# A change to a kernel

A Trainium2 kernel in Tile. Each change is traced through the code before it is run; then its result is given, and at the end why.

## The inputs

From the reference program:

~~~python
D_MODEL = 1024
BATCH = 1
SEQ = 512
DEPTH = 2
DEC_BATCH = 8
DEC_SEQ = 1
PAST_LEN = 1024
PAGE_SIZE = 128
D_FF = 2816
CONV_CH = D_MODEL // 2
CONV_A_WIDTH = 31
LRU_CH = D_MODEL // 2
LRU_BLOCKS = 8
LRU_BLOCK = LRU_CH // LRU_BLOCKS
CONV_B_WIDTH = 4
LRU_C = 8.0
ATT_HEADS = 8
ATT_HD = 64
ATT_VD = 2 * ATT_HD
N_MEM = 256
XATT_HEADS = 4
XATT_HD = D_MODEL // XATT_HEADS
Q_BLOCK = 128
N_EVEN = (DEPTH + 1) // 2
N_ODD = DEPTH // 2
EPS = 1e-6
NEG_INF = -1e30
kernel_name = 'hybrid_conformer_rglru_diffattn_step'
~~~

The reference program's inputs, by name, type and shape:

~~~text
x_prompt: float32 [1, 512, 1024]
x_sample: float32 [8, 1, 1024]
state_conv_a: float32 [1, 8, 30, 512]
state_conv_b: float32 [1, 8, 3, 512]
state_lru: float32 [1, 8, 512]
cache_k: float32 [1, 80, 128, 8, 128]
cache_v: float32 [1, 80, 128, 8, 128]
cache_mem_k: float32 [2, 8, 256, 4, 256]
cache_mem_v: float32 [2, 8, 256, 4, 256]
page_table: int32 [8, 8]
mem_prompt: float32 [1, 256, 1024]
ffn1_g: float32 [2, 1024]
ffn1_w_in: float32 [2, 1024, 5632]
ffn1_w_out: float32 [2, 2816, 1024]
mix_g: float32 [2, 1024]
even_w_in: float32 [1, 1024, 2048]
conv_a_w: float32 [1, 31, 512]
conv_a_b: float32 [1, 512]
conv_a_ln_g: float32 [1, 512]
conv_a_ln_b: float32 [1, 512]
conv_b_w: float32 [1, 4, 512]
conv_b_b: float32 [1, 512]
lru_w_a: float32 [1, 8, 64, 64]
lru_b_a: float32 [1, 512]
lru_w_x: float32 [1, 8, 64, 64]
lru_b_x: float32 [1, 512]
lru_lambda: float32 [1, 512]
even_w_out: float32 [1, 1024, 1024]
attn_w_in: float32 [1, 1024, 3072]
lam_q1: float32 [1, 64]
lam_k1: float32 [1, 64]
lam_q2: float32 [1, 64]
lam_k2: float32 [1, 64]
attn_subln_g: float32 [1, 128]
attn_w_out: float32 [1, 1024, 1024]
xattn_g: float32 [2, 1024]
xattn_w_q: float32 [2, 1024, 1024]
xattn_w_kv: float32 [2, 1024, 2048]
xattn_w_out: float32 [2, 1024, 1024]
ffn2_g: float32 [2, 1024]
ffn2_w_in: float32 [2, 1024, 5632]
ffn2_w_out: float32 [2, 2816, 1024]
final_g: float32 [1024]
~~~

## The kernel

This version passes the check below. Parts that the changes do not touch are left out, as marked.

~~~python
import math
from contextlib import ExitStack
import concourse.bass as bass
import concourse.tile as tile
from concourse import mybir
from concourse.masks import make_identity
F32 = mybir.dt.float32
R32 = mybir.dt.float32r
BF16 = mybir.dt.bfloat16
I32 = mybir.dt.int32
AF = mybir.ActivationFunctionType
OP = mybir.AluOpType
AX = mybir.AxisListType
P = 128
D = 1024
KT = 8
T = 512
NS = 8
TT = T + NS
# ... lines 20 to 43 left out
def halves(ap, n):
    return ap.rearrange("p (s n) -> p s n", s=2, n=n)
class Weights:
# ... lines 47 to 53 left out
        t = self.raw_pool.tile([P, KT, P], F32, name="wraw", tag="wraw")
# ... lines 55 to 62 left out
        hi = self.split_pool.tile([P, KT, P], R32, name="whi", tag="whi")
# ... lines 64 to 71 left out
    def prime(self, ahead=None):
        self.load()
        while self.n_split < min(len(self.plan), self.at + 1 + (self.ahead_split if ahead is None else ahead)):
# ... lines 75 to 82 left out
class Background:
# ... lines 84 to 87 left out
    def step(self):
        self.busy = True
        c = None
        while self.gens and c is None:
# ... lines 92 to 97 left out
    def tick(self, us):
# ... lines 99 to 104 left out
        while self.budget > 0:
            c = self.step()
            if c is None:
# ... lines 108 to 110 left out
    def drain(self):
        while self.step() is not None:
            pass
class Filler:
# ... lines 115 to 118 left out
    def one(self):
        while self.gens:
            try:
                return next(self.gens[0])
            except StopIteration:
                self.gens.pop(0)
        return None
    def fill(self, us):
        self.credit += us
        while self.credit > 0:
            c = self.one()
            if c is None:
                self.credit = 0.0
                return
            self.credit -= c
    def until(self, cond):
        while not cond():
            assert self.one() is not None
    def all(self):
        while self.one() is not None:
            pass
def build(tc, a, outs):
    nc = tc.nc
    (o_yp, o_ys, o_pca, o_pcb, o_plru, o_pk, o_pv, o_pmk, o_pmv,
     o_sca, o_scb, o_slru, o_sk, o_sv) = outs
    ctx = ExitStack()
    V, S, G, PE = nc.vector, nc.scalar, nc.gpsimd, nc.tensor
    bg = Background()
    cst = ctx.enter_context(tc.tile_pool(name="cst", bufs=1))
    res = ctx.enter_context(tc.tile_pool(name="res", bufs=1))
# ... lines 149 to 159 stand in the diff
    def wsrc(w, r0, nk, c0):
        return w[r0:r0 + nk * P, c0:c0 + P].rearrange("(k p) c -> p k c", p=P)
    def unit(key, w, r0, nk, c0, whole=False):
        plan.append((key, wsrc(w, r0, nk, c0), nk, whole))
    CHUNKS = [(0, 8), (8, 8), (16, 6)]
    CHUNKS_LAST = [(16, 6), (0, 8), (8, 8)]
    PLAIN = {"f1_0": (0, 1, 2, 8, 16), "f2_0": (0, 1, 2, 8, 16), "f1_1": (0, 8, 16)}
    LAG = 2
    def plan_ffn(tag, win, wout, chunks=CHUNKS, plain=None):
        for f0, nf in chunks:
            for f in range(f0, f0 + nf):
                whole = plain is not None and f not in plain
                unit((tag, "g", f), win, 0, KT, f * P, whole)
                unit((tag, "u", f), win, 0, KT, FF + f * P, whole)
            for o in range(KT):
                unit((tag, "o", f0, o), wout, f0 * P, nf, o * P)
    def plan_sq(tag, w, n=KT, o0=0, whole=False):
        for o in range(o0, n):
            unit((tag, o), w, 0, KT, o * P, whole)
    plan_ffn("f1_0", a["ffn1_w_in"][0], a["ffn1_w_out"][0], plain=PLAIN["f1_0"])
    for i in range(4):
        unit(("z", i), a["even_w_in"][0], 0, KT, i * P)
        unit(("z", 4 + i), a["even_w_in"][0], 0, KT, (4 + i) * P)
    for i in range(8, 16):
        unit(("z", i), a["even_w_in"][0], 0, KT, i * P)
    plan_sq("kv0", a["xattn_w_kv"][0], 16, whole=True)
    plan_sq("mo0", a["even_w_out"][0], 2)
    plan_sq("kv1", a["xattn_w_kv"][1], KV1_EARLY, whole=True)
# ... lines 188 to 195 left out
    for h in range(KT):
        unit(("ak", h), a["attn_w_in"][0], 0, KT, D + h * P)
        unit(("av", h), a["attn_w_in"][0], 0, KT, 2 * D + h * P)
# ... lines 199 to 207 left out
    ones = cst.tile([P, P], F32, name="ones")
    V.memset(ones, 1.0)
    eps_t = cst.tile([P, 1], F32, name="eps_t")
    V.memset(eps_t, EPS)
# ... lines 212 to 226 left out
    lamT = prmB[:, 24:28]
    cbW = prmB[:, 28:44]
    sublnG = prmB[:, 44:45]
    class Norm:
        def __init__(self, which, l, hilo=True, seven=None):
            self.which, self.l, self.hilo, self.seven = which, l, hilo, seven
            self.act, self.done = [], set()
            self.ss = res.tile([P, TT], F32, name="ssum", tag="ssum", bufs=1)
            self._rstd = res.tile([P, TT], F32, name="rstd", tag="rstd", bufs=1)
        def tile_(self, k, c0=0, c1=TT):
            self.parts(k, c0, c1)
            self.square(k, c0, c1)
            if self.seven and k % 2:
                for _ in self.seven.operands(self, k // 2):
                    pass
        def parts(self, k, c0=0, c1=TT):
            x = xT[k][:, c0:c1]
            if self.hilo:
                if len(self.act) == k:
                    self.act.append((acts.tile([P, TT], R32, name="ah", tag="ah"),
                                     acts.tile([P, TT], R32, name="al", tag="al")))
                ah, al = self.act[k]
                g = gcol(self.which, self.l, k)
                S.activation(ah[:, c0:c1], x, AF.Copy, scale=g)
                V.scalar_tensor_tensor(al[:, c0:c1], x, g, f32(ah[:, c0:c1]), op0=OP.mult, op1=OP.subtract)
        def square(self, k, c0=0, c1=TT):
            x = xT[k][:, c0:c1]
            if k == 0:
# ... lines 255 to 261 stand in the diff
                todo = [r for r in ((0, T), (T, TT)) if r not in self.done and c0 <= r[0] and r[1] <= c1]
                if len(todo) == 2:
                    todo = [(0, TT)]
                for r in todo:
                    self._finish(*r)
                    self.done.add(r)
                self.done.add((c0, c1))
            return self._rstd[:, c0:c1]
        def _finish(self, c0, c1):
            n = (c1 - c0) // 2
            p = ps()
            for s in range(2):
                PE.matmul(p[:, s, :n], ones, self.ss[:, c0 + s * n:c0 + (s + 1) * n], start=True, stop=True)
            sd = t2("sd")
            S.activation(halves(sd[:, c0:c1], n), p[:, :, :n], AF.Ln, bias=eps_t, scale=1.0 / D)
            S.activation(self._rstd[:, c0:c1], sd[:, c0:c1], AF.Exp, scale=-0.5)
    H2 = TT // 2
    def mmq(p, hl, act, j, n, first, last):
        hi, lo = hl
        ah, al = act
        for m, (w, x) in enumerate(((hi, ah), (hi, al), (lo, ah))):
            for s in range(2):
                PE.matmul(p[:, s, :n], w[:, j, :], x[:, s * n:(s + 1) * n],
                          start=first and m == 0, stop=last and m == 2)
        us = 6 * n / 2340.0
        bg.tick(us)
        return us
    def mm3(p, hl, act, n, ks=None):
        ks = list(range(len(act)) if ks is None else ks)
        for j, k in enumerate(ks):
            mmq(p, hl, act[k], k, n, j == 0, j == len(ks) - 1)
    def mm3_gen(p, hl, act, n):
        for k in range(len(act)):
            yield mmq(p, hl, act[k], k, n, k == 0, k == len(act) - 1)
    def new_pair():
        return (acts.tile([P, TT], R32, name="ah", tag="ah"), acts.tile([P, TT], R32, name="al", tag="al"))
    def split(src, c0=0, c1=TT):
        hi, lo = new_pair()
        S.copy(hi[:, c0:c1], src[:, c0:c1])
        V.tensor_sub(lo[:, c0:c1], src[:, c0:c1], f32(hi[:, c0:c1]))
        return hi, lo
    split_act = []
    def split_psum(p, n):
        hi, lo = new_pair()
        split_act.append(S.copy(halves(hi[:, :2 * n], n), p[:, :, :n]))
        V.tensor_sub(halves(lo[:, :2 * n], n), p[:, :, :n], halves(f32(hi[:, :2 * n]), n))
        return hi, lo
    def scaled(p, rstd, name, out=None):
        n = rstd.shape[-1] // 2
        t = t2(name) if out is None else out
        V.tensor_mul(halves(t[:, :2 * n], n), p[:, :, :n], halves(rstd, n))
        return t
    class Seven:
# ... lines 315 to 317 left out
        def operands(self, nrm, j):
            e, o = xT[2 * j], xT[2 * j + 1]
            ge, go = (gcol(nrm.which, nrm.l, k) for k in (2 * j, 2 * j + 1))
            sc = self.pool.tile([P, 5, H2], F32, name="tsc", tag="tsc")
            xo = t2("xo")
            S.activation(sc[:, 0::4, :], e.rearrange("p (s n) -> p s n", s=2), AF.Copy, scale=ge)
            S.activation(xo, o, AF.Copy, scale=go)
            yield
            b22 = xo[:, H2:]
            V.tensor_sub(sc[:, 0, :], sc[:, 4, :], sc[:, 0, :])
            V.tensor_sub(sc[:, 1:3, :], sc[:, 0::4, :], b22[:, None, :].to_broadcast([P, 2, H2]))
            V.tensor_add(sc[:, 3, :], xo[:, :H2], sc[:, 1, :])
            yield
            hi = self.pool.tile([P, 4, H2], R32, name="th", tag=f"th{j}")
            lo = self.pool.tile([P, 4, H2], R32, name="tl", tag=f"tl{j}")
# ... lines 333 to 335 left out
        def prep(self, tag, f, out):
# ... lines 337 to 340 left out
            def pair(tag, pool, shape, bufs=None):
                kw = {} if bufs is None else {"bufs": bufs}
                return tuple(pool.tile(shape, R32, name=tag[0] + x, tag=tag[1] + x, **kw) for x in ("hi", "lo"))
            s12 = self.pool.tile([P, 2, 4, P], F32, name="sums", tag="sums", bufs=2)
            gh, gl = (wspl.tile([P, KT, P], R32, name=x, tag=x) for x in ("whi", "wlo"))
# ... lines 346 to 352 left out
            h12, l12 = pair("ss", self.pool, [P, 2, 4, P], 3)
# ... lines 354 to 356 left out
            V.tensor_add(s43[:, 0], a12, s12[:, 1])
            S.copy(h12[:, 1], s12[:, 1])
            yield
            V.tensor_sub(l12, s12, f32(h12))
            V.tensor_sub(s43[:, 1], a21, a11)
            h43, l43 = pair("ss", self.pool, [P, 2, 4, P], 3)
            S.copy(h43[:, 0], s43[:, 0])
            yield
            S.copy(h43[:, 1], s43[:, 1])
            yield
            V.tensor_sub(l43, s43, f32(h43))
            h22, l22 = pair("ww", self.pool, [P, 4, P], 2)
            S.copy(h22, a22)
            V.tensor_sub(l22, a22, f32(h22))
            out.update(a11=(gh[:, 0::2, :], gl[:, 0::2, :]), a12=(gh[:, 1::2, :], gl[:, 1::2, :]), a22=(h22, l22),
                       s1=(h12[:, 0], l12[:, 0]), s2=(h12[:, 1], l12[:, 1]),
                       s4=(h43[:, 0], l43[:, 0]), s3=(h43[:, 1], l43[:, 1]))
        def product(self, dst, w, ops, first):
            with (tc.issue_after(self.last) if self.last else ExitStack()):
                for j in range(4):
                    xh, xl = ops(j)
                    for m, (wt, x) in enumerate(((w[0], xh), (w[0], xl), (w[1], xh))):
                        e = PE.matmul(dst[:, :H2], wt[:, j, :], x, start=first and j == 0 and m == 0,
                                      stop=j == 3 and m == 2, skip_group_check=True)
            self.last = e.ins
            bg.tick(12 * H2 / 2340.0)
        def run(self, nrm, w, step, before):
            def b(k, s):
# ... lines 385 to 392 stand in the diff
            self.product(A, w["a11"], b(0, 0), True)
            S.copy(g[:, lower], A)
            before()
            step()
            self.product(B, w["s1"], t(0), True)
            S.copy(u[:, upper], B)
            step()
            self.product(C, w["a12"], b(1, 0), True)
            V.tensor_add(g[:, lower], g[:, lower], C)
            step()
            self.product(A, w["s2"], t(1), False)
            S.copy(g[:, upper], A)
            step()
            self.product(B, w["s4"], b(1, 1), False)
            V.tensor_add(g[:, upper], g[:, upper], B)
            V.tensor_mul(g, g, r)
            step()
            self.product(E, w["a22"], t(3), True)
            S.activation(g, g, AF.Silu)
            step()
            self.product(A, w["s3"], t(2), False)
            S.copy(u[:, lower], A)
            V.tensor_add(u[:, upper], u[:, upper], A)
            V.tensor_add(u[:, lower], u[:, lower], E)
            step()
            def rest():
                V.tensor_mul(u, g, u)
                return split(u)
            return rest
    def ffn7(tag, nrm, post, seven, chunks=CHUNKS, first=iter(())):
        plain = PLAIN[tag]
        for ci, (f0, nf) in enumerate(chunks):
            hs, after = [], []
            def rest():
                while after:
                    hs.append(after.pop(0)())
            def outs():
                ws.prime(0)
                for _ in range(6):
                    yield
                ws.prime(1)
            w = None
            for f in range(f0, f0 + nf):
                nxt, todo = {}, first
                def step():
                    next(todo, None)
                if f in plain:
# ... lines 440 to 454 stand in the diff
                        u = t2("u")
                        V.tensor_mul(halves(u, H2), halves(g, H2), pu[:, :, :H2])
                        return split(u)
                    after.append(last)
                else:
                    todo = seven.prep(tag, f + 1, nxt) if f + 1 < f0 + nf else outs()
                    after.append(seven.run(nrm, w, step, rest))
                if todo is not first:
                    for _ in todo:
                        pass
                w = nxt
            rest()
            r = nrm.rstd()
            for o in range(KT):
                p = ps()
                mm3(p, ws.next((tag, "o", f0, o)), hs, H2)
                t = scaled(p, r, "t")
                V.scalar_tensor_tensor(xT[o], t, 0.5, xT[o], op0=OP.mult, op1=OP.add)
                if ci == len(chunks) - 1:
                    post(o)
    def ffn(tag, nrm, post, chunks=CHUNKS, lag=None):
        act = nrm.act
        for ci, (f0, nf) in enumerate(chunks):
            cols = T if lag and ci < LAG else TT
            n = cols // 2
            if lag and ci == LAG:
                lag()
            hs = []
            for f in range(f0, f0 + nf):
                pg = ps()
                mm3(pg, ws.next((tag, "g", f)), act, n)
                pu = ps()
                mm3(pu, ws.next((tag, "u", f)), act, n)
                g = scaled(pg, nrm.rstd(0, cols), "g")
                S.activation(g[:, :cols], g[:, :cols], AF.Silu)
                u = scaled(pu, nrm.rstd(0, cols), "u")
# ... lines 491 to 493 left out
            for o in range(KT):
                p = ps()
                mm3(p, ws.next((tag, "o", f0, o)), hs, n)
                x = halves(xT[o][:, :cols], n)
# ... lines 498 to 500 left out
    def to_rows(srcs, dst):
        for c, s in enumerate(srcs):
            n = s.shape[-1]
            PE.transpose(dst[:n, c // 4, (c % 4) * P:(c % 4 + 1) * P], s, ident)
    def row_scale(nrm, out, mult):
        r = nrm.rstd(0, TT) if (0, TT) in nrm.done else nrm.rstd(0, T)
# ... lines 507 to 510 left out
    scrK = [drp.tile([D, 256], F32, name=f"scrK{l}") for l in range(2)]
    scrV = [drp.tile([256, D], F32, name=f"scrV{l}") for l in range(2)]
    scrM = drp.tile([D, 256], F32, name="scrM")
# ... lines 514 to 543 left out
    with ExitStack() as ctx1:
        sp = ctx1.enter_context(tc.tile_pool(name="start", bufs=1))
# ... lines 546 to 548 left out
        ctx2 = ExitStack()
        sp = ctx2.enter_context(tc.tile_pool(name="xin", bufs=1))
        rg = sp.tile([72, P], F32, name="rg")
        for n, (nm, r) in enumerate((("ffn1_g", 16), ("mix_g", 16), ("xattn_g", 16), ("ffn2_g", 16), ("final_g", 8))):
# ... lines 553 to 555 left out
        for tb in range(4):
            xi = sp.tile([P, D], F32, name=f"xin{tb}")
            nc.sync.dma_start(xi, a["x_prompt"][0, tb * P:(tb + 1) * P, :])
            xin.append(xi)
        xis = sp.tile([NS, D], F32, name="xis")
        S.dma_start(xis, a["x_sample"][:, 0, :])
        ws.load()
        pg = ps()
        PE.transpose(pg[:, 0, :72], rg, ident[:72, :72])
        for k in range(KT):
            PE.transpose(pg[:, 1, k * NS:(k + 1) * NS], xis[:, k * P:(k + 1) * P], ident[:NS, :NS])
        V.tensor_copy(gains, pg[:, 0, :72])
        for k in range(KT):
            S.copy(xT[k][:, T:], pg[:, 1, k * NS:(k + 1) * NS])
        n0 = Norm("ffn1", 0)
        px = [ps() for _ in range(4)]
# ... lines 572 to 574 left out
        ws.prime(0)
        for k in range(KT):
            e = (V.tensor_copy if k // 2 % 2 == 0 else S.copy)(xT[k][:, :T], px[k // 2][:, k % 2, :])
            n0.parts(k)
        with tc.issue_after(e.ins):
            ws.prime(1)
        for k in range(KT):
            n0.square(k)
        ctx2.close()
        r = 0
        for nm in ("conv_a_b", "conv_a_ln_g", "conv_a_ln_b", "conv_b_b", "lru_b_a", "lru_b_x", "lru_lambda"):
            G.dma_start(rb[r:r + 4], a[nm][0].rearrange("(r c) -> r c", c=P))
            r += 4
        G.dma_start(rb[28:44], a["conv_b_w"][0].rearrange("t (r c) -> (t r) c", c=P))
        G.dma_start(rb[44:45], a["attn_subln_g"])
        G.dma_start(rc, a["conv_a_w"][0].rearrange("t (r c) -> (t r) c", c=P))
        G.dma_start(rh, a["state_lru"][0].rearrange("b (r c) -> (b r) c", c=P))
        def start_params():
            yield 10.0
            pg = ps()
            PE.transpose(pg[:, 0, :45], rb, ident[:45, :45])
            PE.transpose(pg[:, 0, 64:188], rc, ident[:124, :124])
            PE.transpose(pg[:, 0, 192:224], rh, ident[:32, :32])
            V.tensor_copy(prmB, pg[:, 0, :45])
            V.tensor_copy(cw.rearrange("p t i -> p (t i)"), pg[:, 0, 64:188])
            V.tensor_copy(h0T.rearrange("p b i -> p (b i)"), pg[:, 0, 192:224])
            yield 0.1
        bg.rate = 0.3
# ... lines 603 to 610 stand in the diff
            return acts.tile([P, TT], F32, name="big" + tag, tag=tag)
        with tc.tile_pool(name="mix0", bufs=1) as mp:
            us = mp.tile([P, 4, NS, W_A], F32, name="us")
            rs = mp.tile([P, 4, NS, 4], F32, name="rs")
            ue = mp.tile([P, 4, 30 + T], F32, name="ue")
            re = mp.tile([P, 4, 3 + T], F32, name="re")
            mem = mp.tile([P, 2, D], F32, name="mem")
            S.dma_start(mem, a["mem_prompt"][0].rearrange("(t p) d -> p t d", p=P))
            hist = mp.tile([120, 2, 512], F32, name="hist", tag="stg")
            G.dma_start(hist, a["state_conv_a"][0].rearrange("(q b) t c -> (b t) q c", q=2))
            histb = mp.tile([24, 512], F32, name="histb", tag="stgb")
            G.dma_start(histb, a["state_conv_b"][0].rearrange("b t c -> (b t) c"))
            gws = []
            for nm in ("lru_w_a", "lru_w_x"):
                gw = mp.tile([P, 4, P], F32, name=nm, tag="gw")
                G.memset(gw, 0.0)
                for half in range(2):
                    src = a[nm][0].rearrange("(i s) p c -> s p i c", s=2)[half]
                    G.dma_start(gw[64 * half:64 * half + 64, :, 64 * half:64 * half + 64], src)
                gh = mp.tile([P, 4, P], R32, name=nm + "h")
                gl = mp.tile([P, 4, P], R32, name=nm + "l")
                S.copy(gh, gw)
                V.tensor_sub(gl, gw, f32(gh))
                gws.append((gh, gl))
            G.dma_start(o_sca[0, :, 0:29, :], a["state_conv_a"][0][:, 1:30, :])
            G.dma_start(o_scb[0, :, 0:2, :], a["state_conv_b"][0][:, 1:3, :])
            V.memset(ue[:, :, 0:30], 0.0)
            V.memset(re[:, :, 0:3], 0.0)
# ... lines 639 to 658 left out
            acc, mix = [big("ah") for _ in range(4)], [None] * 8
            prod = mp.tile([P, NS, W_A], F32, name="prod")
            def conv(ii):
                for i in ii:
                    S.activation(acc[i][:, :T], ue[:, i, 0:T], AF.Identity, scale=cw[:, 0, i:i + 1],
                                 bias=caB[:, i:i + 1])
# ... lines 665 to 676 left out
            for i in range(4):
                pv = ps()
                mm3(pv, ws.next(("z", i)), act, H2)
                val = scaled(pv, nrm.rstd(), "val")
                pgt = ps()
                mm3(pgt, ws.next(("z", 4 + i)), act, H2)
                gt = scaled(pgt, nrm.rstd(), "gt")
# ... lines 684 to 689 left out
            for i in range(4):
                p = ps()
                mm3(p, ws.next(("z", 8 + i)), act, H2)
                t = scaled(p, nrm.rstd(), "br")
# ... lines 694 to 717 left out
            ge = [big("ah") for _ in range(4)]
            hl = mp.tile([P, 4, 1 + NS], F32, name="hl")
            def lru():
                yield from decay()
                xr = [big("al") for _ in range(4)]
                gr = [big("ah") for _ in range(4)]
                gi = [big("al") for _ in range(4)]
                for i in range(4):
                    S.activation(xr[i][:, :T], re[:, i, 0:T], AF.Identity, scale=cbW[:, i:i + 1], bias=cbB[:, i:i + 1])
                    V.tensor_scalar(xr[i][:, T:], rs[:, i, :, 0], cbW[:, i:i + 1], cbB[:, i:i + 1],
                                    op0=OP.mult, op1=OP.add)
                for i0 in (0, 2):
# ... lines 730 to 737 left out
                    for i in (i0, i0 + 1):
                        xh, xl = split(xr[i])
                        yield 2.0
                        for (gh, gl), dst, bias in ((gws[0], gr, lbA), (gws[1], gi, lbX)):
                            p = ps()
                            mmq(p, (gh, gl), (xh, xl), i, H2, True, True)
                            S.activation(halves(dst[i], H2), p[:, :, :H2], AF.Sigmoid, bias=bias[:, i:i + 1])
                yield 1.0
                for i in range(4):
                    q = t2("q")
                    S.activation(q, gr[i], AF.Exp, scale=cc[:, i:i + 1])
                    S.activation(gr[i], gr[i], AF.Tanh, scale=ch[:, i:i + 1])
# ... lines 750 to 753 left out
                    S.activation(gr[i], gr[i], AF.Relu, scale=-1.0)
                    S.activation(em, em, AF.Identity, scale=-1.0, bias=1.0)
# ... lines 756 to 771 left out
            def norm_a():
                def channel_mean(src):
                    s1 = t2("cm")
# ... lines 775 to 778 left out
                    for s in range(2):
                        PE.matmul(p[:, s, :H2], ones, s1[:, s * H2:(s + 1) * H2], start=True, stop=True)
                    return p
                p = channel_mean(acc)
                sq = [big("al") for _ in range(4)]
                for i in range(4):
                    V.scalar_tensor_tensor(halves(acc[i], H2), p[:, :, :H2], -1.0 / 512, halves(acc[i], H2),
                                           op0=OP.mult, op1=OP.add)
                    S.activation(sq[i], acc[i], AF.Square)
                p = channel_mean(sq)
                sd = t2("lsd")
                S.activation(halves(sd, H2), p[:, :, :H2], AF.Ln, bias=eps_t, scale=1.0 / 512)
                S.activation(sd, sd, AF.Exp, scale=-0.5)
                for i in range(4):
                    V.tensor_mul(acc[i], acc[i], sd)
                    S.activation(acc[i], acc[i], AF.Silu, scale=lnG[:, i:i + 1], bias=lnB[:, i:i + 1])
                    mix[i] = split(acc[i])
                    yield 1.0
            def both(x, y):
# ... lines 798 to 807 left out
            bg.add(both(lru(), conv((2, 3))))
            for i in range(4):
                p = ps()
                mm3(p, ws.next(("z", 12 + i)), act, H2)
                scaled(p, nrm.rstd(), "bg", out=ge[i])
            for _ in mem_kv(0, memT, mp, range(16)):
# ... lines 814 to 817 left out
            for o in range(2):
                p = ps()
                hl_ = ws.next(("mo0", o))
                for j, k in enumerate((4, 5, 6, 7)):
                    mmq(p, hl_, mix[k], k, H2, j == 0, False)
# ... lines 823 to 825 left out
            for _ in mem_kv(1, memT, mp, range(KV1_EARLY)):
                pass
            for o in range(KT):
                if o < 2:
                    p, hl_ = early[o]
                    for k in range(4):
                        mmq(p, hl_, mix[k], k, H2, False, k == 3)
                else:
                    p = ps()
                    mm3(p, ws.next(("mo0", o)), mix, H2)
                V.tensor_add(halves(xT[o], H2), p[:, :, :H2], halves(xT[o], H2))
# ... lines 837 to 867 left out
    class Pages:
# ... lines 869 to 873 left out
        def less(self, pool):
            self.slots, self.k = [x for x in self.slots[self.k:] + self.slots[:self.k] if x[0] is not pool], 0
# ... lines 876 to 879 left out
        def next(self):
            while self.n < min(len(self.loads), self.at + len(self.slots)):
                pool, bufs = self.slots[self.k]
                self.k = (self.k + 1) % len(self.slots)
                t = pool.tile([P, D], F32, name="page", tag="pg", bufs=bufs)
# ... lines 885 to 896 left out
    def small_linear(inp, units, pool, pages):
# ... lines 898 to 900 left out
        for o, (_, nk) in enumerate(units):
# ... lines 902 to 911 left out
        rows = pool.tile([P, D], F32, name="rows", tag="pr", bufs=PRB)
# ... lines 913 to 932 left out
    def rows_to_dram(qs, pool, name):
        p = ps()
        to_rows([qs[:, f, :] for f in range(KT)], p)
        r = pool.tile([NS, D], F32, name="qrow", tag="pr", bufs=PRB)
        S.copy(r.rearrange("p (s n) -> p s n", s=2), p[:NS])
        d = drp.tile([NS, D], F32, name=name)
        G.dma_start(d, r)
        return d
    def av_rows_to_features(p, dst, g, pool, by_head):
        rows = pool.tile([P, D], F32, name="rows", tag="pr", bufs=PRB)
# ... lines 943 to 965 left out
    def xattn_sample(l, qs, pool, dst, pages):
# ... lines 967 to 969 left out
        for b, t in MEM_BT:
            if t == 0:
                bq = pool.tile([P, D], F32, name="bq", tag="bq")
                G.dma_start(bq, qd[b:b + 1, :].to_broadcast([P, D]))
            kt = pages.next()
            for h in range(4):
                c = slice(h * 256, (h + 1) * 256)
                pr = pool.tile([P, 256 if l == 0 else D], F32, name="prx", tag="prx" if l == 0 else "pr",
# ... lines 978 to 986 left out
        pr = pool.tile([32, D], F32, name="xpr", tag="pr", bufs=PRB)[:, :256]
        V.reduce_max(st[:, 0:1], p[:32, 0, :256], axis=AX.X)
        V.tensor_scalar(st[:, 1:2], st[:, 0:1], -1.0 / 16, None, op0=OP.mult)
        S.activation(pr, p[:32, 0, :256], AF.Exp, bias=st[:, 1:2], scale=1.0 / 16, accum_out=st[:, 2:3])
# ... lines 991 to 1020 left out
    class XHead:
# ... lines 1022 to 1033 left out
        def scores(self):
# ... lines 1035 to 1048 left out
            for qb in range(4):
                S.activation(pr[:, qb, :], pv[:, qb, :], AF.Exp, bias=st[:, 1, qb:qb + 1],
                             scale=self.rs16[:, qb:qb + 1], accum_out=st[:, 2, qb:qb + 1])
# ... lines 1052 to 1082 left out
    class OutProj:
# ... lines 1084 to 1093 left out
        def finish(self):
            for o in range(KT):
# ... lines 1096 to 1100 left out
                x = halves(xT[o][:, :T], 256)
                V.tensor_add(x, p[:, :, :256], x)
                self.post(o, 0, T)
    def xattn(l, nrm, nnext, pool, cols, on_q, extra, first):
        act, n = nrm.act, cols // 2
# ... lines 1106 to 1108 left out
        def proj(h):
            pair = []
            for f in (2 * h, 2 * h + 1):
                p = ps()
                yield from mm3_gen(p, ws.next((f"xq{l}", f)), act, n)
                if f == 0:
                    nrm.rstd(0, cols)
# ... lines 1116 to 1118 left out
        for h in range(4):
            if h < first:
                for _ in proj(h):
# ... lines 1122 to 1129 left out
        row_scale(nrm, rs16, 1.0 / 16)
# ... lines 1131 to 1144 left out
    def xattn0(nrm, nnext):
        with tc.tile_pool(name="xa0", bufs=2) as pool:
            qs = pool.tile([P, KT, NS], F32, name="qs", tag="qs", bufs=1)
            os_ = pad32(pool, "pad")
            def on_q(f, p):
                V.tensor_mul(qs[:, f, :], p[:, 1, H2 - NS:H2], nrm.rstd()[:, T:])
# ... lines 1151 to 1166 left out
            xattn(0, nrm, nnext, pool, TT, on_q, extra, XF0)
# ... lines 1168 to 1179 left out
        V.memset(ind[64 * m:64 * m + 64, m:m + 1], 1.0)
    idx = cst.tile([P, 64], I32, name="idx")
    lamc = cst.tile([P, 4], F32, name="lamc")
    gsub = cst.tile([P, 1], F32, name="gsub")
    V.tensor_scalar(gsub, sublnG, 1.0 - LAM_INIT, None, op0=OP.mult)
    with tc.tile_pool(name="l1c", bufs=1) as lp:
        jp = lp.tile([P, P], F32, name="jp")
        G.iota(jp, pattern=[[1, P]], base=0, channel_multiplier=-1, allow_small_or_imprecise_dtypes=True)
        V.tensor_scalar(maskb, jp, 0.0, NEG, op0=OP.is_gt, op1=OP.mult)
        pr_ = lp.tile([P, 1], F32, name="pr_")
        G.iota(pr_, pattern=[[0, 1]], base=0, channel_multiplier=1, allow_small_or_imprecise_dtypes=True)
        pti = lp.tile([P, 64], I32, name="pti")
        G.dma_start(pti, a["page_table"].rearrange("b j -> (b j)")[None, :].to_broadcast([P, 64]))
        ptf = lp.tile([P, 64], F32, name="ptf")
        V.tensor_copy(ptf, pti)
        V.tensor_scalar(idx, ptf, 128.0, pr_, op0=OP.mult, op1=OP.add)
        lq = lp.tile([P, 4, 64], F32, name="lq")
        for j, nm in enumerate(("lam_q1", "lam_k1", "lam_q2", "lam_k2")):
            G.dma_start(lq[:, j, :], a[nm].to_broadcast([P, 64]))
        for j in range(2):
            V.tensor_mul(lq[:, 2 * j, :], lq[:, 2 * j, :], lq[:, 2 * j + 1, :])
            V.reduce_sum(lamc[:, j:j + 1], lq[:, 2 * j, :], axis=AX.X)
        S.activation(lamc[:, 0:2], lamc[:, 0:2], AF.Exp)
        V.tensor_sub(lamc[:, 2:3], lamc[:, 1:2], lamc[:, 0:1])
        V.tensor_scalar(lamc[:, 2:3], lamc[:, 2:3], -LAM_INIT, None, op0=OP.add)
        V.memset(lamc[0:32, 3:4], 1.0)
        V.tensor_copy(lamc[32:64, 3:4], lamc[32:64, 2:3])
    neglam = lamc[:, 2:3]
# ... lines 1208 to 1217 stand in the diff
        kc = a["cache_k"][0].rearrange("n p h d -> (n p) (h d)")
        vc = a["cache_v"][0].rearrange("n p h d -> (n p) (h d)")
        def pload(src, b, j):
            def f(t):
                G.indirect_dma_start(out=t, out_offset=None, in_=src,
                                     in_offset=bass.IndirectOffsetOnAxis(ap=idx[:, b * 8 + j:b * 8 + j + 1], axis=0))
            return f
        att = pool.tile([P, KT, NS], F32, name="atts", tag="atts", bufs=1)
        pn = pool.tile([P, KT, NS], F32, name="pn", tag="pn", bufs=1)
        order = []
        for g in range(2):
            bj = [(b, j) for b in range(4 * g, 4 * g + 4) for j in range(8)]
            order.append(bj)
        seq = [("k", 0)] * 32 + [("k", 1)] * K1
        nk, nv = 32 - K1, 32
        while nk or nv:
            if nk:
                seq.append(("k", 1))
                nk -= 1
            for _ in range(V_PER_K):
                if nv:
                    seq.append(("v", 0))
                    nv -= 1
        seq += [("v", 1)] * 32
        its = {(c, g): iter(order[g]) for c in "kv" for g in range(2)}
        pages.add([pload(kc if x[0] == "k" else vc, *next(its[x])) for x in seq])
        page_order()
        w_all = [None, None]
        def k_steps(g):
# ... lines 1247 to 1250 left out
            for b, j in order[g]:
                if j == 0:
                    bq = pool.tile([P, D], F32, name="bq", tag="bq")
                    G.dma_start(bq, qd[b:b + 1, :].to_broadcast([P, D]))
                kt = pages.next()
                pr = pool.tile([P, D], F32, name="pr", tag="pr", bufs=PRB)
# ... lines 1257 to 1261 left out
        def softmax(g):
# ... lines 1263 to 1281 left out
            S.activation(pm, p[:64], AF.Exp, bias=nm_, scale=0.125, accum_out=l_)
            S.activation(pnew, snew, AF.Exp, bias=nm_, scale=0.125)
# ... lines 1284 to 1322 left out
        held = 0.0
        for x in seq:
# ... lines 1325 to 1337 left out
            yield (C_V if c is None else c) + held
# ... lines 1339 to 1349 left out
        PE.matmul(p[:, 0, 0:64], ones, pn_, start=True, stop=True)
        yield 0.5
        S.activation(pn_, p[:, 0, 0:64], AF.Sqrt, bias=eps_t, scale=1.0 / P)
# ... lines 1353 to 1355 left out
    def layer1(nrm, nx, nf, sp):
        act = nrm.act
# ... lines 1358 to 1362 left out
        def sample_norm(which, xs):
            sq = sp.tile([P, KT, NS], F32, name="sqs", tag="sqs", bufs=1)
            s8 = sp.tile([P, 2, NS], F32, name="s8", tag="s8", bufs=1)
            V.tensor_mul(sq, xs, xs)
            V.reduce_sum(s8[:, 0, :], sq.rearrange("p k b -> p b k"), axis=AX.X)
            yield 0.7
            p = ps()
            PE.matmul(p[:, 0, 0:NS], ones, s8[:, 0, :], start=True, stop=True)
            yield 0.7
            S.activation(s8[:, 1, :], p[:, 0, 0:NS], AF.Sqrt, bias=eps_t, scale=1.0 / D)
# ... lines 1373 to 1382 left out
        for f0, nf_ in CHUNKS_LAST[:LAG]:
            for c0 in (0, FF):
                late.append([(wsrc(a["ffn2_w_in"][1], 0, KT, c0 + (f0 + f) * P), KT) for f in range(nf_)])
            late.append([(wsrc(a["ffn2_w_out"][1], f0 * P, nf_, o * P), nf_) for o in range(KT)])
# ... lines 1387 to 1402 left out
        with tc.tile_pool(name="at1", bufs=2) as pool:
            rs8 = pool.tile([P, 4], F32, name="rs8", tag="rs8", bufs=1)
            q = []
            for h in range(KT):
                p = ps()
                mm3(p, ws.next(("aq", h)), act, H2)
                r = nrm.rstd()
                q.append(split_psum(p, H2))
                last_act = split_act[-1].ins
                V.tensor_mul(qs[:, h, :], p[:, 1, H2 - NS:H2], r[:, T:])
                if h == 1:
                    row_scale(nrm, rs8, 0.125)
# ... lines 1415 to 1424 left out
            def kv_gen():
                for h in range(KT):
                    p = ps()
                    for c in mm3_gen(p, ws.next(("ak", h)), act, H2):
                        due()
                        yield c
                    k_ = scaled(p, nrm.rstd(), "k")
# ... lines 1432 to 1444 left out
                    for c in mm3_gen(p, ws.next(("av", h)), act, H2):
                        due()
                        yield c
                    v_ = scaled(p, nrm.rstd(), "v")
# ... lines 1449 to 1475 left out
            def A(h, qb):
# ... lines 1477 to 1480 left out
                for x, (qi, ki) in enumerate(((0, 0), (0, 1), (1, 0))):
                    for m in range(2):
                        r = slice(64 * m, 64 * m + 64)
# ... lines 1484 to 1492 left out
                for m in range(2):
                    S.activation(pr[:, m, :nk], p[:, m, :nk], AF.Exp, bias=st[:, 1, m:m + 1], scale=sc8,
# ... lines 1495 to 1497 left out
                S.activation(pr[:, 1, :nk], pr[:, 1, :nk], AF.Copy, scale=st[:, 4, 0:1])
# ... lines 1499 to 1501 left out
            def B(h, qb):
# ... lines 1503 to 1517 left out
            def C(h):
                vp = kvs.pop(h)[1]
                po = ps()
                for kt in range(4):
                    mv = {part: wt[part][:, 4 * kt if kt < 3 else 7:3 * kt + 4 if kt < 3 else 8, :].rearrange("p j q -> p (j q)") for part in "hl"}
                    for x, (vi, part) in enumerate(((0, "h"), (0, "l"), (1, "h"))):
                        PE.matmul(po[:, 0, kt * P:], vp[:, vi, kt, :], mv[part], start=kt == 0 and x == 0,
                                  stop=kt == 3 and x == 2, skip_group_check=True)
                sq = t2("sq")
                S.activation(sq[:, :T], po[:, 0, :], AF.Square)
                state["av"] = (po, sq)
            def E(h):
                po, sq = state.pop("av")
                PE.matmul(po[:, 1, :], ones, sq[:, :T], start=True, stop=True)
                S.activation(sq[:, :T], po[:, 1, :], AF.Ln, bias=eps_t, scale=1.0 / P)
                S.activation(sq[:, :T], sq[:, :T], AF.Exp, scale=-0.5)
                V.tensor_mul(sq[:, :T], sq[:, :T], po[:, 0, :])
                hi, lo = new_pair()
                S.activation(hi[:, :T], sq[:, :T], AF.Copy, scale=gsub)
                V.scalar_tensor_tensor(lo[:, :T], sq[:, :T], gsub, f32(hi[:, :T]), op0=OP.mult, op1=OP.subtract)
                q[h] = None
                O.append((hi, lo))
            with tc.issue_after(last_act):
                S.preload_act_table_set("natural_log_exp_and_others")
            N = 4 * KT
            for n in range(N + 1):
                h, qb = divmod(n, 4)
                if n < N:
# ... lines 1546 to 1548 left out
                    A(h, qb)
                fl.fill(F1)
                if n > 0:
                    B(*divmod(n - 1, 4))
                fl.fill(F2)
                if n > 0 and n % 4 == 0:
                    C(n // 4 - 1)
                fl.fill(F2)
                if n > 4 and n % 4 == 1:
                    E(n // 4 - 1)
            fl.fill(1.0)
            E(KT - 1)
# ... lines 1561 to 1563 left out
        with tc.tile_pool(name="xa1", bufs=2) as pool, tc.tile_pool(name="pgx", bufs=2) as px:
# ... lines 1565 to 1568 left out
        def lag():
            bg.drain()
            for src, dst in ((ks, o_sk), (vs, o_sv)):
                p = ps()
                to_rows([src[:, f, :] for f in range(KT)], p)
                r = sp.tile([NS, D], F32, name="qrow", tag="pr", bufs=PRB)
# ... lines 1575 to 1581 left out
        def catch_up():
            yield from sample_norm("ffn2", xs)
            hpad = pad32(pages.slots[0][0], "hpad")
            for n, (f0, nf_) in enumerate(CHUNKS_LAST[:LAG]):
                g = yield from small_linear(pad, late[3 * n], sp, pages)
                u = yield from small_linear(pad, late[3 * n + 1], sp, pages)
                S.activation(g[:, :nf_], g[:, :nf_], AF.Silu)
# ... lines 1589 to 1597 left out
    nl = Norm("final", 0, hilo=False)
    with ExitStack() as ctx2:
        sp = ctx2.enter_context(tc.tile_pool(name="smp", bufs=2))
        lag, pages = layer1(nmix, nx, nf, sp)
        pages.more(ctx2.enter_context(tc.tile_pool(name="late", bufs=2)), PGL)
# ... lines 1603 to 1605 left out
        def post(o):
# ... lines 1607 to 1610 left out
            if o < KT - 1:
                nl.tile_(o)
                e = S.activation(xg[o], xT[o], AF.Copy, scale=gcol("final", 0, o))
                if o == 1:
                    with tc.issue_after(e.ins):
                        S.preload_act_table_set("sqrt_and_others")
# ... lines 1617 to 1619 left out
    with tc.tile_pool(name="fin", bufs=2) as pool:
        sq7 = t2("sq7")
        S.activation(sq7, xT[KT - 1], AF.Square)
        r5 = pool.tile([P, 5], F32, name="r5", bufs=1)
        V.memset(r5, 1.0)
        toks = [slice(tb * P, (tb + 1) * P) for tb in range(4)] + [slice(T, TT)]
        pss = ps()
        def sums(src, first):
            for tb in range(5):
                n = P if tb < 4 else NS
                PE.matmul(pss[:n, tb // 4, tb % 4:tb % 4 + 1], src[:, toks[tb]], ones[:, 0:1],
                          start=first and tb % 4 == 0, stop=not first, skip_group_check=True)
        def rows(tb):
            p = ps()
            to_rows([xg[k][:, toks[tb]] for k in range(KT)], p)
            return p
        sums(nl.ss, True)
        p = rows(4)
        ys = pool.tile([NS, 2, 512], F32, name="ys", bufs=1)
        V.tensor_copy(ys, p[:NS])
        sums(sq7, False)
        S.activation(r5[:, 0:4], pss[:, 0, 0:4], AF.Sqrt, bias=eps_t, scale=1.0 / D)
        S.activation(r5[:NS, 4:5], pss[:NS, 1, 0:1], AF.Sqrt, bias=eps_t[:NS], scale=1.0 / D)
        V.reciprocal(r5, r5)
        for tb in range(4):
            p = rows(tb)
            for s in range(2):
                y = pool.tile([P, 512], F32, name="y", tag="y", bufs=8)
                if tb % 2 == 0:
                    V.tensor_scalar(y, p[:, s], r5[:, tb:tb + 1], None, op0=OP.mult)
                else:
                    S.activation(y, p[:, s], AF.Copy, scale=r5[:, tb:tb + 1])
# ... lines 1652 to 1657 stand in the diff
        'conv_a_w', 'conv_a_b', 'conv_a_ln_g', 'conv_a_ln_b', 'conv_b_w', 'conv_b_b', 'lru_w_a', 'lru_b_a',
        'lru_w_x', 'lru_b_x', 'lru_lambda', 'even_w_out', 'attn_w_in', 'lam_q1', 'lam_k1', 'lam_q2', 'lam_k2',
        'attn_subln_g', 'attn_w_out', 'xattn_g', 'xattn_w_q', 'xattn_w_kv', 'xattn_w_out', 'ffn2_g', 'ffn2_w_in',
        'ffn2_w_out', 'final_g']
_OUTS = [((1, 512, 1024), 'float32'), ((8, 1, 1024), 'float32'), ((1, 1, 30, 512), 'float32'),
         ((1, 1, 3, 512), 'float32'), ((1, 1, 512), 'float32'), ((1, 1, 512, 8, 128), 'float32'),
         ((1, 1, 512, 8, 128), 'float32'), ((2, 1, 256, 4, 256), 'float32'), ((2, 1, 256, 4, 256), 'float32'),
         ((1, 8, 30, 512), 'float32'), ((1, 8, 3, 512), 'float32'), ((1, 8, 512), 'float32'),
         ((1, 8, 1, 8, 128), 'float32'), ((1, 8, 1, 8, 128), 'float32')]
def kernel(**inputs):
    import numpy as _np
    import concourse.bacc as _bacc
    from concourse.bass_utils import run_bass_kernel_spmd as _run
    nc = _bacc.Bacc("TRN2", target_bir_lowering=False, num_devices=1)
    arrays, args = {}, {}
    for name in _INS:
        a = _np.asarray(inputs[name])
        arrays[f"in_{name}_dram"] = _np.ascontiguousarray(a)
        args[name] = nc.dram_tensor(f"in_{name}_dram", a.shape, mybir.dt.from_np(a.dtype), kind="ExternalInput").ap()
    outs = [nc.dram_tensor(f"out_{i}_dram", shape, mybir.dt.from_np(_np.dtype(dtype)), kind="ExternalOutput").ap()
            for i, (shape, dtype) in enumerate(_OUTS)]
    with tile.TileContext(nc) as tc:
        build(tc, args, outs)
    r = _run(nc, [arrays], core_ids=[0])
    got = [_np.asarray(r.results[0][f"out_{i}_dram"]) for i in range(len(_OUTS))]
    return tuple(g.reshape(s).astype(d, copy=False) for g, (s, d) in zip(got, _OUTS))
~~~

## The check

Each version is built for the chip and then run in the instruction-level simulator with its race detector on. The run must end, and the outputs must be finite and agree with the reference within bounds. A version can fail by a data race, a semaphore race, a deadlock, NaN or inf, wrong values, a read of memory that it has not written, or a refusal by the build. The simulator fills memory that was never written with NaN and refuses most reads of bytes that still belong to an earlier tile. Tile gives a tile its slot at its first write; tiles of one tag take their slots in the order in which the code first writes them, while other ready work may be reordered; a deadlock over slots is found when the kernel is built.

## Change 1, to the kernel above

~~~diff
--- before.py
+++ after.py
@@ -149,11 +149,21 @@
     acts = ctx.enter_context(tc.tile_pool(name="acts", bufs=AB))
     wrawp = ctx.enter_context(tc.tile_pool(name="wrawp", bufs=4))
     wspl = ctx.enter_context(tc.tile_pool(name="wspl", bufs=WB))
-    psp = ctx.enter_context(tc.tile_pool(name="psp", bufs=4, space=bass.MemoryType.PSUM))
+    psum = {"ctx": ExitStack()}
+    def banks(single):
+        psum["ctx"].close()
+        psum["ctx"] = ExitStack()
+        psum["two"] = psum["ctx"].enter_context(
+            tc.tile_pool(name="psp", bufs=2 if single else 4, space=bass.MemoryType.PSUM))
+        if single:
+            psum["one"] = psum["ctx"].enter_context(tc.tile_pool(name="ps1", bufs=4, space=bass.MemoryType.PSUM))
+    banks(False)
     drp = ctx.enter_context(tc.tile_pool(name="drp", bufs=1, space=bass.MemoryType.DRAM))
     tmp = ctx.enter_context(tc.tile_pool(name="tmp", bufs=TB))
     def ps():
-        return psp.tile([P, 2, 512], F32, name="ps", tag="ps")
+        return psum["two"].tile([P, 2, 512], F32, name="ps", tag="ps")
+    def ps1():
+        return psum["one"].tile([P, 512], F32, name="p1", tag="p1")
     def t2(name="t2"):
         return tmp.tile([P, TT], F32, name=name, tag="t2")
     plan = []
@@ -255,7 +265,10 @@
                 S.activation(self.ss[:, c0:c1], x, AF.Square)
             else:
                 sq = t2("sq")
-                S.activation(sq[:, c0:c1], x, AF.Square)
+                e = S.activation(sq[:, c0:c1], x, AF.Square)
+                if k == KT - 1 and self.hilo and c1 > T - 1 and c0 == 0:
+                    with tc.issue_after(e.ins):
+                        S.preload_act_table_set("natural_log_exp_and_others")
                 V.tensor_add(self.ss[:, c0:c1], self.ss[:, c0:c1], sq[:, c0:c1])
         def rstd(self, c0=0, c1=TT):
             if (c0, c1) not in self.done and (0, TT) not in self.done:
@@ -385,8 +398,9 @@
                 return lambda j: tuple(x[:, s * H2:(s + 1) * H2] for x in nrm.act[2 * j + k])
             def t(i):
                 return lambda j: tuple(x[:, i, :] for x in self.T[j])
-            pa, pc = ps(), ps()
-            A, B, C, E = (p[:, s, :H2] for p in (pa, pc) for s in range(2))
+            A, B = ps1()[:, :H2], ps1()[:, :H2]
+            pc = ps()
+            C, E = (pc[:, s, :H2] for s in range(2))
             g, u = t2("g"), t2("u")
             lower, upper = slice(0, H2), slice(H2, TT)
             r = nrm.rstd()
@@ -440,15 +454,16 @@
                     pg = ps()
                     for _ in mm3_gen(pg, ws.next((tag, "g", f)), nrm.act, H2):
                         step()
-                    g = scaled(pg, nrm.rstd(), "g")
-                    S.activation(g, g, AF.Silu)
                     wu = ws.next((tag, "u", f))
                     if f + 1 < f0 + nf and f + 1 not in plain:
                         for _ in first:
                             pass
                         todo = seven.prep(tag, f + 1, nxt)
                     pu = ps()
-                    for _ in mm3_gen(pu, wu, nrm.act, H2):
+                    for j, _ in enumerate(mm3_gen(pu, wu, nrm.act, H2)):
+                        if j == (4 if f == f0 else 0):
+                            g = scaled(pg, nrm.rstd(), "g")
+                            S.activation(g, g, AF.Silu)
                         step()
                     rest()
                     def last(g=g, pu=pu):
@@ -603,8 +618,10 @@
         bg.add(start_params())
         nmix = Norm("mix", 0)
         seven = Seven(ctx1.enter_context(tc.tile_pool(name="seven", bufs=1)))
+        banks(True)
         ffn7("f1_0", n0, nmix.tile_, seven, first=(x for j in range(KT // 2) for x in seven.operands(n0, j)))
         bg.drain()
+        banks(False)
     def even_mixer(nrm, post):
         act = nrm.act
         def big(tag):
@@ -1208,10 +1225,12 @@
     rowco = lamc[:64, 3:4]
     with tc.tile_pool(name="seven", bufs=1) as pool:
         seven = Seven(pool)
+        banks(True)
         n1 = Norm("ffn1", 1, seven=seven)
         ffn7("f2_0", nf, n1.tile_, seven, first=(x for j in range(KT // 2) for x in seven.operands(nf, j)))
         nmix = Norm("mix", 1)
         ffn7("f1_1", n1, nmix.tile_, seven)
+        banks(False)
     def self_attn_sample(qs, ks, vs, pool, dst, ready, pages, page_order):
         qd = rows_to_dram(qs, pool, "qad")
         yield 1.0
@@ -1652,6 +1671,7 @@
                 nc.sync.dma_start(o_yp[0, toks[tb], s * 512:(s + 1) * 512], y)
         V.tensor_scalar(ys, ys, r5[:NS, 4:5], None, op0=OP.mult)
         S.dma_start(o_ys[:, 0, :], ys.rearrange("p s n -> p (s n)"))
+    psum["ctx"].close()
     ctx.close()
 _INS = ['x_prompt', 'x_sample', 'state_conv_a', 'state_conv_b', 'state_lru', 'cache_k', 'cache_v', 'cache_mem_k',
         'cache_mem_v', 'page_table', 'mem_prompt', 'ffn1_g', 'ffn1_w_in', 'ffn1_w_out', 'mix_g', 'even_w_in',
~~~

### Trace

1. The hunks in order.
- Hunk 1: pool `psp` (4 slots of `[P, 2, 512]` F32) becomes `banks(single)`. False gives 4 two-bank slots. True gives 2 two-bank slots (`psum["two"]`, tag `ps`) and 4 one-bank slots (`psum["one"]`, tag `p1`).
- Hunk 2: `Norm.square` adds a table preload behind the last Square.
- Hunk 3: `Seven.run` takes A and B from `ps1()`, and C and E from one `ps()`.
- Hunk 4: in the plain path of `ffn7`, `scaled(pg, nrm.rstd(), "g")` and its Silu move into the loop of `pu`, at `j == 4` for `f == f0` and at `j == 0` otherwise.
- Hunks 5 and 6: `banks(True)` and `banks(False)` stand around the `ffn7` calls.
- Hunk 7: `psum["ctx"].close()` at the end.

2. PSUM space. A `[P, 2, 512]` F32 tile is 4096 bytes per partition, two banks. `banks(False)` takes 4 × 2 = 8 banks. `banks(True)` takes 2 × 2 + 4 × 1 = 8 banks. The Trainium skill's PSUM page gives 8 banks of 2 KiB per partition, so both modes fit exactly. All PSUM tiles come from these pools, and the close in `banks` precedes the next open, so they do not add up.

3. Is a tile carried over a switch? At the first `banks(True)` the `px` tiles have been copied by `e = (V.tensor_copy ... S.copy)(xT[k][:, :T], px[k // 2]...)` and the start `pg` has been copied to `gains` and `xT`. `start_params` calls `ps()` only when stepped, and `bg.drain()` finishes it before `banks(False)`. At the second switch the content of `bg` is decided by left-out lines, so nothing is claimed there.

4. Hunk 2. For k = 7, `e` is the Square into `sq`, and the preload gets an edge behind it on ScalarE. It writes no tile. `self.hilo` keeps it away from `nl`. For `post(o, 0, T)`, c1 = 512 > 511 and c0 = 0, so it fires once there too. The same call already stands in `layer1` with the same set name. The following `V.tensor_add` still reads the same `sq`. No data moves.

5. Hunk 3, accumulation. `product(A, w["a11"], b(0, 0), True)` starts the group, and `product(A, w["s2"], t(1), False)` adds to it after `S.copy(g[:, lower], A)`. B goes True with s1, then False with s4; A goes on with s3, False. Each of A, B, C and E is alone in a 2 KiB bank, 260 columns being 1040 bytes. The PSUM page says that a first matmul clears the bits of the whole bank; no neighbour shares A's bank or B's. C and E are halves 0 and 1 of `pc`, two different banks. The flags hold, and the shapes `[P, 260]` match `S.copy(u[:, upper], B)`.

6. Slots of `p1` in `Seven.run`: two per call, four in all, and both are last read within the call. `pc` takes one `ps` slot, first written at the a12 product. For the first seven-unit after a plain one, `before()` reads the old `pu` before that write in the code, and the reader needs no new `ps` tile. No shortage arises there.

7. Hunk 4, who needs `ps` slots in a plain unit? The users are `pg`, `pu`, and `p = ps()` in `Norm._finish`, which `nrm.rstd()` calls on its first use. Under `banks(True)` tag `ps` has two slots. The question is how many of the three are alive together.

8. First trip: `ffn7("f1_0", n0, ...)`, ci = 0, f0 = 0, f = 0. `PLAIN["f1_0"]` contains 0, so the plain path runs. Has `n0` been finished before? `n0.parts(k)` and `n0.square(k)` do not call `rstd`; `seven.operands(n0, j)` does not either. After the last `n0.square(7)` the printed lines up to `ffn7` do not call it. So `n0.done` is empty.
- `pg = ps()`; its eight steps of `mmq` write it: slot 0.
- `wu = ws.next(...)`. f + 1 = 1 is plain, so no prep.
- `pu = ps()`; the first `mmq`, j = 0, writes it: slot 1.
- j = 1, 2, 3: only `step()`.
- j = 4, since `f == f0`: `nrm.rstd()` is evaluated. `(0, TT)` is not in `done`, so `_finish(0, 520)` runs and `p = ps()` is first written by `PE.matmul(p[:, s, :n], ones, self.ss...)`. It is the third tile of the tag.
`start_params` may put its own `pg` somewhere between; it is copied by `V.tensor_copy(prmB, ...)` and its neighbours and frees its slot again, so it changes no count.

9. Can `p` get a slot? Slot 0 is `pg`. Its last reader is `V.tensor_mul(halves(t...), p[:, :, :n], halves(rstd, n))` in `scaled`, which reads `_rstd`. `_rstd` is written by `S.activation(self._rstd[:, c0:c1], sd..., AF.Exp)`, which reads `sd`, which reads `p`. So slot 0 comes free only after `p` is written.

10. Slot 1 is `pu`. Its last reader is in `last`: `V.tensor_mul(halves(u, H2), halves(g, H2), pu[:, :, :H2])`. It reads `g`, the product of that same `scaled` followed by Silu. So slot 1 also waits for `p`. Could reordering put `p` in front of `pu`? Tiles of one tag are first written in code order, and the first matmul of `pu` at j = 0 stands before `p`'s. The order is fixed as pg, pu, p. The cycle is closed: `p` needs the release of `pg` or `pu`, and both need `_rstd`.

11. Was this different before? The old text called `scaled(pg, nrm.rstd(), "g")` before `pu = ps()`, so pg and p were the only two alive, and there were four slots besides. The combination of two slots and the moved call makes the cycle.

12. Remaining plain trips, f = 1: `pu` of f = 0 is alive until `rest()`, `pg` of f = 1 takes the other slot, and the new `pu` waits at its first write. There `scaled(pg, ...)` stands after that write in the code but depends only on `pg` and the finished `_rstd`, on VectorE, so it may go ahead and free the slot. That trip alone would not hang. The f1_1 call starts with f = 0 in the same way, with n1 unfinished in the printed lines, so it repeats the cycle of step 8.

13. Weighing. Space, flags, shapes and the preload hold. The cycle over the two `ps` slots at f = 0 of f1_0 exists on every schedule and comes while slots are allotted, thus in the build, before any value is computed. The forecast is a deadlock over slots.

Verdict before the run: it deadlocks (chance of passing: 4 in 100).

### Result

The version deadlocked.

~~~text
DeadlockException: Deadlock detected!
Tile ps_425 (needed by I-426, InstMatmult from kernel.py::287) is waiting for a slot of tag 'ps' (without tag= or offset=, a tile's tag is its name) of pool 'psp' (bufs=2); all of that tag's slots are held by ps_291, ps_390.
Tile whi_455 (needed by I-457, InstTensorCopy from kernel.py::65) is waiting for a slot of tag 'whi' (without tag= or offset=, a tile's tag is its name) of pool 'wspl' (bufs=2); all of that tag's slots are held by whi_292, whi_386.
Tile wraw_622 (needed by I-623, InstDMACopy from kernel.py::55) is waiting for a slot of tag 'wraw' (without tag= or offset=, a tile's tag is its name) of pool 'wrawp' (bufs=4); all of that tag's slots are held by wraw_137, wraw_384, wraw_453, wraw_572.
If the tiles on a line above must be live at the same time, raise bufs= for their tag or give some of them another tag.
  line 1699, in kernel: with tile.TileContext(nc) as tc:
~~~

## Trying a fix

Steps 8 to 10 found it: ps_291 is pg, ps_390 is pu, and ps_425, written by the `ones` matmul at line 287, is `p` in `Norm._finish`. The repair gives that sum its own slots from idle `p1` and keeps the moved call.

~~~diff
--- before.py
+++ after.py
@@ -154,4 +154,5 @@
         psum["ctx"].close()
         psum["ctx"] = ExitStack()
+        psum["single"] = single
         psum["two"] = psum["ctx"].enter_context(
             tc.tile_pool(name="psp", bufs=2 if single else 4, space=bass.MemoryType.PSUM))
@@ -283,9 +284,14 @@
         def _finish(self, c0, c1):
             n = (c1 - c0) // 2
-            p = ps()
+            if psum["single"]:
+                p = [ps1() for _ in range(2)]
+            else:
+                both_banks = ps()
+                p = [both_banks[:, s] for s in range(2)]
             for s in range(2):
-                PE.matmul(p[:, s, :n], ones, self.ss[:, c0 + s * n:c0 + (s + 1) * n], start=True, stop=True)
+                PE.matmul(p[s][:, :n], ones, self.ss[:, c0 + s * n:c0 + (s + 1) * n], start=True, stop=True)
             sd = t2("sd")
-            S.activation(halves(sd[:, c0:c1], n), p[:, :, :n], AF.Ln, bias=eps_t, scale=1.0 / D)
+            for s in range(2):
+                S.activation(sd[:, c0 + s * n:c0 + (s + 1) * n], p[s][:, :n], AF.Ln, bias=eps_t, scale=1.0 / D)
             S.activation(self._rstd[:, c0:c1], sd[:, c0:c1], AF.Exp, scale=-0.5)
     H2 = TT // 2
~~~

The two sums now take two of the four idle `p1` slots, so `_rstd` no longer waits for `pg` or `pu`, and `scaled` can free `pg`. The same path serves f2_0 and f1_1. PSUM stays at 8 banks, and each Ln reads one 260-column half. The `whi` and `wraw` waits should clear with it. What remains is a fault hidden behind this one: a later two-slot shortage, or a tile carried over a `banks` switch in left-out lines. Chance of passing: 83 in 100.

The patched version passed the check.

The pass confirms that `p` closed the cycle, and that two one-bank tiles in its place break it; the patched version was not run on a chip. The patch cures the fault for the check and keeps the moved call. It gives up one fused Ln for two, also where `psum["single"]` is false. That f2_0 takes the same path rests on left-out lines, since `nf` may be finished earlier. No printed place needs the same mending.

## Why change 1 failed

The deciding rule comes from the check's text: a tile gets its slot at its first write, and tiles of one tag are first written in code order, so a third tile cannot step in front of `pu`. Before the change `rstd()` ran before `pu = ps()`, with four slots, and `pg` could be released without `pu`.

On a chip. The build stops while the instructions are being ordered, so no program exists and nothing reaches a chip.

The trace in hindsight. Steps 8 to 10 decided it, and they hold in their main claim: the third tile of a two-slot tag, with both holders waiting on `_rstd`. Step 8's aside on `start_params` is too broad: between `pu` and `p` its `pg` would itself be the third tile and could get no slot. The message shows that this is not what happened, since its transposes are not the ones reported waiting. The repeat at `f1_1` in step 12 was not reached as a separate fault in the failing version; the patched version avoids it by the same `ps1()` tiles. Step 3 left open what `bg` holds at the second switch; the patched version, with the same switches, shows no fault there.

To carry over. When a change cuts a tag's `bufs`, or moves a consumer past the next tile's first write, list every tile of that tag alive at that point, including one taken inside a lazily run helper such as `_finish`, and ask whether any holder can be released without the tile that waits for a slot.
